# A change to a kernel

A Trainium2 kernel in Tile. Each change is traced through the code before it is run; then its result is given, and at the end why.

## The inputs

From the reference program:

~~~python
D_MODEL = 1024
BATCH = 1
SEQ = 1024
DEPTH = 2
CHUNK = 64
N_A_LAYERS = DEPTH // 2
N_B_LAYERS = DEPTH - N_A_LAYERS
A_HEADS = 8
A_HEAD_K = 128
A_HEAD_V = 128
A_QK_WIDTH = A_HEADS * A_HEAD_K
A_V_WIDTH = A_HEADS * A_HEAD_V
A_CONV = 4
A_CONV_WIDTH = 2 * A_QK_WIDTH + A_V_WIDTH
A_IN_WIDTH = 2 * A_QK_WIDTH + 2 * A_V_WIDTH + 2 * A_HEADS
B_HEADS = 16
B_HEAD_DIM = 64
B_WIDTH = B_HEADS * B_HEAD_DIM
LEFT_CHUNKS = 8
BAND = (LEFT_CHUNKS + 1) * CHUNK
REL_CLIP = 256
FFN_DIM = 2816
FFN_CONV = 3
EPS = 1e-6
NEG_INF = -1e30
kernel_name = "yoco_gdn_chunkattn_convffn"
_drawn_inputs = setup_inputs
def setup_inputs(seed: int = 0) -> dict:
    key = jax.random.key(seed)
    ks = jax.random.split(key, 22)
    def nrm(k, shape, scale):
        return jax.random.normal(k, shape, jnp.float32) * scale
    dt = jnp.exp(jax.random.uniform(ks[5], (N_A_LAYERS, A_HEADS), jnp.float32,
                                    minval=math.log(1e-3), maxval=math.log(1e-1)))
    return {
        "x": nrm(ks[0], (BATCH, SEQ, D_MODEL), 1.0),
        "a_norm": 1.0 + nrm(ks[1], (N_A_LAYERS, D_MODEL), 0.02),
        "a_w_in": nrm(ks[2], (N_A_LAYERS, D_MODEL, A_IN_WIDTH), D_MODEL ** -0.5),
        "a_conv": nrm(ks[3], (N_A_LAYERS, A_CONV, A_CONV_WIDTH), A_CONV ** -0.5),
        "a_A_log": jnp.log(jax.random.uniform(ks[4], (N_A_LAYERS, A_HEADS), jnp.float32, minval=1.0, maxval=16.0)),
        "a_dt_bias": dt + jnp.log(-jnp.expm1(-dt)),
        "a_out_norm": 1.0 + nrm(ks[6], (N_A_LAYERS, A_HEAD_V), 0.02),
        "a_w_out": nrm(ks[7], (N_A_LAYERS, A_V_WIDTH, D_MODEL), A_V_WIDTH ** -0.5),
        "kv_norm": 1.0 + nrm(ks[8], (D_MODEL,), 0.02),
        "w_kv": nrm(ks[9], (D_MODEL, 2 * B_WIDTH), D_MODEL ** -0.5),
        "b_norm": 1.0 + nrm(ks[10], (N_B_LAYERS, D_MODEL), 0.02),
        "b_w_q": nrm(ks[11], (N_B_LAYERS, D_MODEL, B_WIDTH), D_MODEL ** -0.5),
        "b_rel_bias": nrm(ks[12], (N_B_LAYERS, B_HEADS, 2 * REL_CLIP + 1), 0.1),
        "b_w_out": nrm(ks[13], (N_B_LAYERS, B_WIDTH, D_MODEL), B_WIDTH ** -0.5),
        "f_norm": 1.0 + nrm(ks[14], (DEPTH, D_MODEL), 0.02),
        "f_w_up": nrm(ks[15], (DEPTH, D_MODEL, 2 * FFN_DIM), D_MODEL ** -0.5),
        "f_conv": nrm(ks[16], (DEPTH, FFN_CONV, 2 * FFN_DIM), FFN_CONV ** -0.5),
        "f_conv_b": nrm(ks[17], (DEPTH, 2 * FFN_DIM), 0.01),
        "f_w_down": nrm(ks[18], (DEPTH, FFN_DIM, D_MODEL), FFN_DIM ** -0.5),
        "final_norm": 1.0 + nrm(ks[19], (D_MODEL,), 0.02),
    }
def setup_inputs(seed=0):
    import zlib
    import numpy as np
    out = dict(_drawn_inputs(seed))
    spreads = {}
    factors = {'a_out_norm': 4.458,
     'kv_norm': 8.0,
     'b_norm': 8.0,
     'b_rel_bias': 7.741,
     'f_norm': 2.961,
     'f_conv_b': 6.054,
     'final_norm': 2.838}
    for name, (base, spread) in spreads.items():
        noise = np.random.default_rng([zlib.crc32(name.encode()), seed]).standard_normal(out[name].shape)
        drawn = base * np.exp(spread * noise) if base else spread * noise
        out[name] = __import__('jax').numpy.asarray(drawn.astype(out[name].dtype))
    for name, factor in factors.items():
        out[name] = (out[name] * factor).astype(out[name].dtype)
    return out
~~~

## The kernel

This version passes the check below. Parts that the changes do not touch are left out, as marked.

~~~python
from collections import deque
from contextlib import ExitStack
import concourse.bass as bass
import concourse.tile as tile
from concourse import mybir
from concourse.masks import make_identity
from concourse._compat import with_exitstack
F32 = mybir.dt.float32
F32R = mybir.dt.float32r
I32 = mybir.dt.int32
AF = mybir.ActivationFunctionType
ALU = mybir.AluOpType
AX = mybir.AxisListType
P = 128
SEQ = 1024
KT = 8
HALF = 512
NH_A = 8
NH_B = 16
FP = 22
# ... lines 21 to 38 left out
):
    nc = tc.nc
    SB = dict(reuse_waits="tile")
    PS = dict(space=bass.MemoryType.PSUM, reuse_waits="tile")
    const = ctx.enter_context(tc.tile_pool(name="const", bufs=1))
    actp = ctx.enter_context(tc.tile_pool(name="actp", bufs=1))
# ... lines 45 to 69 left out
    epst = const.tile([P, 1], F32, name="epst")
# ... lines 71 to 79 left out
    def split_w(raw, shape, fold=None, on_act=False):
        n = 4 if fold is not None and not on_act else 1
        cut = [slice(i * shape[1] // n, (i + 1) * shape[1] // n) for i in range(n)]
# ... lines 83 to 89 left out
        hi = wp.tile(shape, F32R, name="whi", tag="whi")
        lo = wp.tile(shape, F32R, name="wlo", tag="wlo")
# ... lines 92 to 95 left out
    def load_w(src, c0, k0=0, nk=KT, w=P, fold=None, on_act=False):
# ... lines 97 to 100 left out
    def dense(ps, wt, wcol, rh, rl, ks, s, first=True, last=True):
        hi, lo = wt
# ... lines 103 to 109 left out
    def hs(s):
        return slice(s * HALF, (s + 1) * HALF)
# ... lines 112 to 174 left out
    def dense_gen(load, post):
        wt = load()
        for s in range(2):
            ps = pacc.tile([P, HALF], F32, name="acc", tag="acc", bufs=3)
            for i in range(KT):
                dense(ps, wt, 0, xh, xl, FULL[i : i + 1], s, first=i == 0, last=i == KT - 1)
                yield
            post(s, ps)
    def split_act(dst, src, s, k):
        nc.scalar.copy(dst[0][k][s], src)
        (nc.vector if k % 2 == 0 else nc.gpsimd).tensor_tensor(dst[1][k][s], src, dst[0][k][s].bitcast(F32), op=ALU.subtract)
    rsn = const.tile([P, 2, 8], F32, name="rsn")
    def sum_in_acts(s):
        return actp.tile([P, HALF], F32, name="nacc", tag=f"xl5_{s}")
    env = {"acc": sum_in_acts}
# ... lines 190 to 201 stand in the diff
        rs = rsn[:, s]
        nc.scalar.activation(rs, pss[:, 0:8], AF.Sqrt, scale=1.0 / SEQ, bias=epst)
# ... lines 204 to 220 stand in the diff
        def start():
            act_tiles((0, 1), acts)
            wv.mark("acts")
            for s in range(2):
                for k in range(soon):
                    early(k, s)
            return
            yield
        def go_on():
            begin()
            for k in range(soon, n):
# ... lines 232 to 234 left out
            yield
        def sums(jobs):
            jobs = [(wt, s, h[m][:, hs(s)], alloc(), m) for wt, m, s in jobs]
            begun = False
            for wt, s, hm, ps, m in jobs:
                begun = residual(m, s, hm, ps)
                if begun:
                    yield
            for i in range(n):
                for wt, s, hm, ps, m in jobs:
                    dense(ps, wt, 0, *acts, ks[i : i + 1], s, first=i == 0 and not begun, last=i == n - 1)
                    yield
            for wt, s, hm, ps, m in jobs:
                if begun:
                    nc.vector.tensor_copy(hm, ps)
                else:
                    nc.vector.tensor_tensor(hm, ps, hm, op=ALU.add)
        def first_parts():
            a, b = [load_w(w, m * P, nk=n) for m in range(2)]
            yield from sums([(a, 0, 0), (a, 0, 1), (b, 1, 0)])
            yield from sums([(b, 1, 1)])
        def part(m, halves):
            wt = load_w(w, m * P, nk=n)
            for s in halves:
                yield from sums([(wt, m, s)])
        def rest(s):
            w_ = 1024 // (KT - n)
            it = norm_steps(h, s, g, normed, keep=True)
            for c in range(KT - n):
                wt = load_w(w, c * w_, k0=n, nk=KT - n, w=w_)
                for m in range(c * w_ // P, (c + 1) * w_ // P):
                    ps = alloc()
                    dense(ps, wt, m * P - c * w_, *acts, [(k - n, k) for k in range(n, KT)], s)
                    yield
                    nc.vector.tensor_tensor(h[m][:, hs(s)], ps, h[m][:, hs(s)], op=ALU.add)
                    nc.sync.dma_start(out=d_r[m][:, hs(s)], in_=h[m][:, hs(s)])
                    next(it)
# ... lines 272 to 274 left out
            def go():
                t0 = wv.now
                next(it)
                yield
                wv.late.append((lambda: True, lambda: t0 + 3, it))
# ... lines 280 to 295 left out
    pacc = main_ps.enter_context(tc.tile_pool(name="pacc", bufs=3, **PS))
    pchain = main_ps.enter_context(tc.tile_pool(name="pchain", bufs=2, **PS))
    paux = main_ps.enter_context(tc.tile_pool(name="paux", bufs=3, **PS))
# ... lines 299 to 302 left out
    with ExitStack() as ph:
        wp = ph.enter_context(tc.tile_pool(name="wp0", bufs=2, **SB))
        dp = ph.enter_context(tc.tile_pool(name="dp", bufs=1, **SB))
# ... lines 306 to 311 left out
        dq = early_dp.enter_context(tc.tile_pool(name="dq", bufs=1, side="right", **SB))
# ... lines 313 to 333 left out
        def project(m, dst, key, need=()):
            dd = []
            def post(s, ps):
                if s == 0:
                    dd.append(dst())
                    dd.append(dp.tile([P, 4], F32, name="halo", tag="halo", bufs=2))
# ... lines 340 to 420 left out
        def invert_blocks(g):
            d_m, d_u = d_ms[g], d_us[g]
            B = dq.tile([64, 32, 32], F32, name="B", tag="B", bufs=1)
            tmp = dq.tile([64, 1024], F32, name="Btmp", tag="Btmp", bufs=1)
            nc.sync.dma_start(out=B, in_=d_m.rearrange("a s c b j i -> (a s c b) j i"))
            nc.gpsimd.memset(B.rearrange("p j i -> p (j i)")[:, 0:1024:33], 1.0)
            def column(i):
                t_ = tmp[:, 0 : i * i].rearrange("p (c j) -> p c j", c=i)
# ... lines 429 to 446 left out
        def merge(hd, s):
# ... lines 448 to 459 left out
            X = dp.tile([P, 4, 32], F32, name="X", tag="X", bufs=1)
# ... lines 461 to 571 left out
        def take_x(i):
            if i % 2 == 0:
                t_ = dp.tile([P, 2, SEQ], F32, name="xt", tag="kq", bufs=4)
                x_tiles.extend(t_[:, j] for j in range(2))
            nc.sync.dma_start(out=x_tiles[i], in_=x[i * P : (i + 1) * P, :])
        def norm_x(i):
            t_ = x_tiles[i]
            jk = dq.tile([P, SEQ], F32, name="xj", tag="vT", bufs=2)
# ... lines 580 to 661 left out
                    ps = pacc.tile([P, HALF], F32, name="acc", tag="acc", bufs=3)
# ... lines 663 to 702 left out
        def after(key, n):
            return lambda: wv.at[key] + n
# ... lines 705 to 723 left out
        ring = []
        def spare():
            if not ring:
                for _ in range(2):
                    t_ = dp.tile([P, 2, SEQ], F32, name="spare", tag="kq", bufs=4)
# ... lines 729 to 732 left out
        env["aux"] = lambda name: paux.tile([P, HALF], F32, name=name, tag="pa")
# ... lines 734 to 753 left out
        with tc.manual_schedule(engines={mybir.EngineType.PE}):
# ... lines 755 to 761 left out
            for _ in range((1, 1, 2, 0)[1]):
                gate_z(next(zs))
# ... lines 764 to 766 left out
            for g in range(4):
                if g < 2:
                    queue_kq(g + 2)
                    queue_v(g + 2)
                    for _ in range((1, 1, 2, 0)[2 + g]):
                        gate_z(next(zs))
                if g == 2:
                    for hd in zs:
                        gate_z(hd)
                    acts, normed, tails = queue_out(
                        a_w_out, h, 6, 6, d_r0, add_x, early_yz, wv.has(("chain", 2, 1)), lambda s: wv.has(("act", 6, s), ("act", 7, s)), g_f[:, 0],
                        lambda: pacc.tile([P, HALF], F32, name="acco", tag="acc", bufs=3),
# ... lines 779 to 783 left out
            for g in range(4):
                for s in range(2):
                    wv.until(wv.has(*[(w, hd, s) for w in ("prep", "merged") for hd in pair(g)]), *((2, 1.0, 0.8) if g + s == 0 else (1.4, 1.2, 1.2)))
                    for c in range(4 * s, 4 * s + 4):
                        its = [step(hd, c, st, *parts[hd, s], Us[hd, s]) for hd in pair(g)]
                        while its:
                            for it in list(its):
                                try:
                                    next(it)
                                except StopIteration:
                                    its.remove(it)
# ... lines 795 to 799 left out
    def two_tiles(wts, tail):
        pss = [[pacc.tile([P, HALF], F32, name="acc", tag="u", bufs=4) for _ in range(2)] for _ in wts]
        for s in range(2):
            for n, (ps, wt) in enumerate(zip(pss, wts)):
                for i in range(KT):
                    dense(ps[s], wt, 0, xh, xl, FULL[i : i + 1], s, first=i == 0, last=i == KT - 1)
                    if (n, i) in ((0, 6), (1, 3)):
                        next(tail, None)
            for _ in tail:
                pass
            yield pss
    def ffn(layer, h, hp, xs, tail, d_r, last):
        w_up, w_dn = f_w_up[layer], f_w_down[layer]
        sub, add = ALU.subtract, ALU.add
        tt = lambda eng, o, a, b, op: eng.tensor_tensor(o, a, b, op=op)
# ... lines 815 to 822 stand in the diff
            jobs.setdefault(max(i, 0), []).append((rank, f))
        def cut(src, ring):
            hi, lo = [wf.tile([P, HALF], F32R, name=ring + x, tag=ring + x, bufs=3 if ring == "u" else 2) for x in "hl"]
            nc.scalar.copy(hi, src)
            tt(nc.gpsimd, lo, src, hi.bitcast(F32), sub)
            return hi, lo
        def triple(ps, w, x, cw, first, last):
            mm(ps, w[0][:, cw], x[0], start=first, stop=False, skip_group_check=True)
            mm(ps, w[0][:, cw], x[1], start=False, stop=False, skip_group_check=True)
            mm(ps, w[1][:, cw], x[0], start=False, stop=last, skip_group_check=True)
        kc = [slice(k * P, (k + 1) * P) for k in range(4)]
        lo4, hi4 = range(4), range(4, 8)
        own = lambda ks, s: [(xs[0][k][s], xs[1][k][s]) for k in ks]
# ... lines 836 to 862 stand in the diff
            k0, m = 4 * (q % 10 - 1), j if q < 20 else FP + j
            nc.sync.dma_start(out=t_, in_=w_up[k0 * P : (k0 + 4) * P, m * P : (m + 1) * P].rearrange("(k p) m -> p k m", p=P))
            raw[j, q] = t_.rearrange("p k m -> p (k m)")
        def operand(j, n):
            a = lambda q: raw[j, q]
            if n == 7:
                tt(nc.vector, a(21), a(11), a(21), sub)
            elif n == 6:
                tt(nc.vector, a(21), a(22), a(21), sub)
            elif n == 5:
                tt(nc.vector, a(11), a(21), a(11), add)
            elif n == 3:
                tt(nc.vector, a(12), a(12), a(21), sub)
            ops[j, n] = cut(a({1: 11, 2: 12, 7: 21, 6: 21, 5: 11, 4: 22, 3: 12}[n]), "u")
        pre, conv_t, hid, keep, bank = {}, {}, {}, {}, {}
# ... lines 878 to 881 left out
        def taps(j, v, step, c0=0, c1=SEQ):
            w, m = cf[:, layer, FP * v + j, :], FP * v + j
            if (j, v) not in conv_t:
                conv_t[j, v] = tp.tile([P, SEQ], F32, name=("gate", "val")[v], tag=("gate", "val")[v])
            t_, p_ = conv_t[j, v], pre[j][v]
            if step == 0:
                nc.scalar.activation(t_[:, c0:c1], p_[:, c0:c1], AF.Identity, scale=w[:, 2:3], bias=cfb[:, layer, m : m + 1])
            else:
                a = max(c0, step)
                nc.vector.scalar_tensor_tensor(t_[:, a:c1], p_[:, a - step : c1 - step], w[:, 2 - step : 3 - step], t_[:, a:c1], op0=ALU.mult, op1=ALU.add)
        def silu(j, c0=0, c1=SEQ):
            nc.scalar.activation(conv_t[j, 0][:, c0:c1], conv_t[j, 0][:, c0:c1], AF.Silu)
        def gated(j, c0=0, c1=SEQ):
            tt(nc.vector, conv_t[j, 1][:, c0:c1], conv_t[j, 1][:, c0:c1], conv_t[j, 0][:, c0:c1], ALU.mult)
        def hidden(j, c0=0, c1=SEQ):
            if j not in hid:
                if j == FP - 1:
                    hid[j] = [fin.tile([P, SEQ], F32R, name=f"hid{i}", tag=f"hid{i}") for i in "hl"]
                else:
                    hid[j] = [hp.tile([P, SEQ], F32R, name=f"hid{i}", tag=f"h{layer + 1}_{2 * (j % 3) + n}") for n, i in enumerate("hl")]
            (hh, hl), v_ = hid[j], conv_t[j, 1]
            nc.scalar.copy(hh[:, c0:c1], v_[:, c0:c1])
            tt(nc.vector, hl[:, c0:c1], v_[:, c0:c1], hh[:, c0:c1].bitcast(F32), sub)
        def product(j, n):
# ... lines 906 to 908 left out
            for k in range(4):
                triple(bank[j, o], ops[j, n], X[n][k], kc[k], o == n and k == 0, k == 3)
        def after(j, n):
            p_ = bank[j, {2: 1, 4: 7, 3: 5}.get(n, n)]
            g_, v_ = new_pre(j)
            if n == 1:
                keep[j] = tp.tile([P, HALF], F32, name="keep", tag="keep", bufs=2)
                nc.scalar.copy(keep[j], p_)
            elif n == 6:
                tt(nc.vector, keep[j], p_, keep[j], add)
                keep[j, 7] = tp.tile([P, HALF], F32, name="keep7", tag="keep7")
                tt(nc.vector, keep[j, 7], bank[j, 7], keep[j], add)
            elif n == 5:
                tt(nc.vector, v_[:, HALF:SEQ], p_, keep[j, 7], add)
            elif n == 2:
                nc.scalar.copy(g_[:, 0:HALF], p_)
            elif n == 4:
                tt(nc.vector, v_[:, 0:HALF], p_, keep[j], add)
            elif n == 3:
                tt(nc.vector, g_[:, HALF:SEQ], p_, keep[j], add)
        pos, dpos = {}, {}
        def step(key, f):
            pos[key] = len(seq)
            seq.append(f)
        ops0 = {}
        first_ps = {}
        def plain(i):
            def f():
# ... lines 937 to 957 stand in the diff
                step((j, s + 1), lambda j=j, n=n: product(j, n))
                i = pos[j, s + 1]
                at(i - 2, lambda j=j, n=n: operand(j, n))
                due[i] = (j, n)
# ... lines 962 to 977 stand in the diff
        for q in (11, 12, 21, 22):
            load(0, q)
        for q in (11, 21, 22):
            load(1, q)
        at(0, lambda: [ops0.__setitem__((r, c), cut(raw[0, 10 * (r + 1) + c + 1], "d" if (r, c) == (1, 1) else "u")) for r, c in ((0, 0), (0, 1), (1, 0), (1, 1))], 0)
# ... lines 983 to 1003 stand in the diff
                lambda: (taps(FP - 1, 0, 2, c0, c1), silu(FP - 1, c0, c1), gated(FP - 1, c0, c1), hidden(FP - 1, c0, c1)),
# ... lines 1005 to 1011 stand in the diff
        at(end, half(0, HALF)[0], 2)
        at(end + 1, half(0, HALF)[1], 2)
# ... lines 1014 to 1027 stand in the diff
                nc.sync.dma_start(out=hr, in_=d_r[u])
            else:
                for c in range(2):
# ... lines 1031 to 1037 stand in the diff
                        x_ = [t_[:, hs(s)] for t_ in hid[2 * g + i]]
                        o = i * 256 + (u % 2) * P
                        triple(ps[:, hs(s)], w_, x_, slice(o, o + P), i == 0, i == 1)
                return
            for t in range(4):
                o_ = ps[:, t * 256 : (t + 1) * 256]
                if g == 0:
                    for c in range(2):
                        nc.tensor.matmul(o_[:, c * P : (c + 1) * P], hrs[g, u][:, c * HALF + t * P : c * HALF + (t + 1) * P], ident, is_transpose=True, start=t % 2 == 0 and c == 0, stop=False, skip_group_check=True)
            for t in range(4):
                o_ = ps[:, t * 256 : (t + 1) * 256]
                tk = slice((4 * (u % 2) + t) * P, (4 * (u % 2) + t + 1) * P)
                for i in range(2):
                    hh, hl = [x_[:, tk] for x_ in hid[2 * g + i]]
                    c = slice(i * 256, (i + 1) * 256)
                    mm(o_, hh, w_[0][:, c], start=i == 0 and g > 0, stop=False, skip_group_check=True)
                    mm(o_, hh, w_[1][:, c], start=False, stop=False, skip_group_check=True)
                    mm(o_, hl, w_[0][:, c], start=False, stop=i == 1, skip_group_check=True)
        def down_sum(g, u):
            hr = hrs[g, u]
            if g == 0 and layer == 1:
                nc.scalar.copy(hr, dps[g, u])
            else:
# ... lines 1061 to 1074 stand in the diff
            t_ = wf.tile([P, nk, w], F32, name="fr", tag=next(raws), bufs=2)
            nc.sync.dma_start(out=t_, in_=w_dn[k0 * P : (k0 + nk) * P, c0 : c0 + w].rearrange("(k p) m -> p k m", p=P))
            fw[key] = t_.rearrange("p k m -> p (k m)")
        k0 = 2 * NG
        fh, fps, norms = {}, {}, []
        n0 = len(seq)
        if layer == 0:
            order = [(0, m) for m in range(KT)] + [(1, m) for m in range(KT)]
            ring = lambda s, m: "d" if s == 0 and m in (3, 4) else "u"
            halves = {}
            def part(s, m, ks):
                def f():
                    if ks[0] == 0:
                        if s == 0 and m in (3, 4):
                            if not halves:
                                halves[0] = pacc.tile([P, SEQ], F32, name="pf", tag="d", bufs=2)
                            fps[s, m] = halves[0][:, hs(m - 3)]
                        else:
                            fps[s, m] = pacc.tile([P, HALF], F32, name="pf", tag="u", bufs=4)
                    for k in ks:
                        triple(fps[s, m], fw[s, m], [t_[:, hs(s)] for t_ in hid[k0 + k]], kc[k], k == 0, k == 3)
                return f
            def closing(s, m):
                def f():
                    tt(nc.vector, fh[m][:, hs(s)], fps[s, m], fh[m][:, hs(s)], add)
                    if m == 0:
                        norms.append(norm_steps(fh, s, None, last))
                    next(norms[s])
                    nc.sync.dma_start(out=d_h[m][:, hs(s)], in_=fh[m][:, hs(s)])
                    if s == 1:
                        for _ in range(1 if m < 2 else 2):
                            next(norms[0], None)
                return f
            for m in range(5):
                step(("f", 0, m, 0), part(0, m, range(3)))
            for m in range(5):
                step(("f", 0, m), part(0, m, range(3, 4)))
            for s, m in order[5:]:
# ... lines 1113 to 1120 stand in the diff
                    fh[m] = fin.tile([P, SEQ], F32, name=f"h{m}", tag=f"h{m}")
# ... lines 1122 to 1139 stand in the diff
                def f():
                    ps = fps[t] = pacc.tile([P, SEQ], F32, name="pf", tag="d", bufs=2)
                    for c in range(2):
                        for k in range(2):
                            hh, hl = [x_[:, t * P : (t + 1) * P] for x_ in hid[k0 + k]]
                            hi, lo = fw[k, c]
                            mm(ps[:, hs(c)], hh, hi, start=k == 0, stop=False)
# ... lines 1147 to 1165 stand in the diff
                for _, f in sorted(jobs.pop(i, ()), key=lambda j_: j_[0]):
                    f()
                if i < len(seq):
                    seq[i]()
        assert not jobs
        left.close()
        return right, norms[1] if norms else None
    main_ps.close()
    main_ps = ctx.enter_context(ExitStack())
    pacc = main_ps.enter_context(tc.tile_pool(name="pacc1", bufs=1, **PS))
    env["aux"] = lambda name: pacc.tile([P, SEQ], F32, name=name, tag="d", bufs=2)
    d_h = [dram.tile([P, SEQ], F32, name=f"d_h{k}") for k in range(KT)]
    xb = ([[None, None] for _ in range(KT)], [[None, None] for _ in range(KT)])
    ctx_f, tail0 = ffn(0, h, hp, normed, tails[0], d_r0, xb)
    ctx_o = ctx.enter_context(ExitStack())
    wp = ctx_o.enter_context(tc.tile_pool(name="wp1", bufs=2, **SB))
    xh, xl = xb
    first = two_tiles([load_w(w_kv, 0, fold=g_kv, on_act=True), load_w(b_w_q, 0, fold=g_b, on_act=True)], tail0)
    next(first)
    ctx_f.close()
    ctx_h.close()
    d_o = [dram.tile([P, SEQ], F32, name=f"d_o{k}") for k in range(KT)]
    with ExitStack() as ph:
        odd = ctx_o.enter_context(tc.tile_pool(name="bp1", bufs=1, **SB))
        bp = ph.enter_context(tc.tile_pool(name="bp", bufs=1, **SB))
        early_bp = ExitStack()
        even = early_bp.enter_context(tc.tile_pool(name="bp0", bufs=1, side="right", **SB))
# ... lines 1193 to 1200 left out
        def queue_kv(p):
            own = [(slice(64 * a, 64 * a + 64), slice(64 - 64 * a, 128 - 64 * a)) for a in range(2)]
            kv = kvs[p] = {}
            def post_k(s, ps):
                if s == 0:
                    kv["k"] = [(odd if p % 2 else even).tile([P, SEQ], F32R, name="kA", tag="kA", bufs=2) for _ in range(2)]
                c, kA = hs(s), kv["k"]
                for a, (r, r2) in enumerate(own):
                    nc.scalar.copy(kA[a][r, c], ps[r])
                    nc.vector.tensor_tensor(kA[a][r2, c], ps[r], kA[a][r, c].bitcast(F32), op=ALU.subtract)
            def post_q(s, ps):
                if s == 0:
                    kv["q"] = [(odd if p % 2 else even).tile([P, SEQ], F32R, name="qA", tag="qA", bufs=2) for _ in range(2)]
                    kv["ql"] = q_low(p % 2)
                c, qA, qL = hs(s), kv["q"], kv["ql"]
                for a, (r, r2) in enumerate(own):
                    nc.scalar.activation(qA[a][r, c], ps[r], AF.Copy, scale=0.125)
# ... lines 1218 to 1221 left out
            def turn(s, vt):
# ... lines 1223 to 1225 left out
                for a in range(2):
                    vs = kv["v"][a][:, 4 * s : 4 * s + 4, :]
                    src = pv[:, :, 64 * a : 64 * a + 64]
# ... lines 1229 to 1248 left out
        def bias_tile(hd):
            b = bp.tile([P, 640], F32, name="bt", tag="bt", bufs=3)
            src = bass.AP(b_bias.tensor, b_bias.offset + hd * 767, [[1, P], [1, 640]])
# ... lines 1252 to 1255 left out
        def scores(a, t, kA, qA, qL, bt):
# ... lines 1257 to 1261 left out
            k0 = (t - nk + 1) * P
# ... lines 1263 to 1275 left out
        def attend(a, tp, kv, sc, oT, more, tail):
# ... lines 1277 to 1324 left out
            for b0 in range(0, len(blocks), 2):
                bl = blocks[b0 : b0 + 2]
                p_ = turn(bl)
# ... lines 1328 to 1331 left out
                tail = lambda b0=b0, bl=bl, p_=p_: apply(b0, bl, *p_)
            last = tail
            def end():
# ... lines 1335 to 1337 left out
        def units():
            for p in range(8):
                oT = (odd if p % 2 else even).tile([P, SEQ], F32, name="oT", tag="oT", bufs=1)
                bts = [bias_tile(2 * p)]
                for a, tp in [(i % 2, i // 2) if p == 7 else (i // 4, i % 4) for i in range(8)]:
                    if a == len(bts):
                        bts.append(bias_tile(2 * p + 1))
                    yield p, a, tp, oT, bts[a]
        def score_steps(u, sc):
            p, a, tp, _, bt = u
# ... lines 1348 to 1355 left out
        env["aux"] = lambda name: pB.tile([P, HALF], F32, name=name, tag="pt", bufs=2)
# ... lines 1357 to 1371 left out
        def last_act(oT, s):
# ... lines 1373 to 1375 left out
            yield
        wv = Weave()
        queue_kv(0)
        main_ps.close()
        pB = ph.enter_context(tc.tile_pool(name="pB", bufs=1, **PS))
        pacc = ph.enter_context(tc.tile_pool(name="paccB", bufs=1, **PS))
        with tc.manual_schedule(engines={mybir.EngineType.PE}):
            for p in range(1, 8):
                queue_kv(p)
            acts, normed, tails = queue_out(
                b_w_out, h, 7, 6, d_r1, add_h, early_o, wv.has(("o", 5)), lambda s: wv.has(("act", s)), g_f[:, 1],
                lambda: pacc.tile([P, HALF], F32, name="acco", tag="acc", bufs=3),
                begin, wv.has(("o", 6)), 4, 3)
            ahead = deque()
            us = units()
            def look():
                u = next(us, None)
                if u is not None:
                    sc = []
                    ahead.append((u, sc))
                    return score_steps(u, sc)
                return iter(())
            for _ in range(2):
                for _ in look():
                    wv.fill(2)
            tail = None
            while ahead:
                (p, a, tp, oT, _), sc = ahead.popleft()
# ... lines 1404 to 1406 left out
                def more():
                    i = next(hook)
                    if i < 6 and (1, 0, 1, 0, 0, 0)[i]:
                        next(steps, None)
                    wv.fill((1.8, 1, 2, 1.7, 2.2, 1)[min(i, 5)])
                tail = attend(a, tp, kvs[p], sc, oT, more, tail)
                def close(tail=tail, p=p, a=a, tp=tp, oT=oT):
                    tail()
                    if p == 7 and a == 1 and tp % 2 == 1:
                        wv.late.append((wv.has("acts"), lambda: 0, last_act(oT, tp // 2)))
                    if p < 7 and (a, tp) == (1, 3):
                        nc.sync.dma_start(out=d_o[p], in_=oT)
                        wv.mark(("o", p))
                tail = close
                for _ in steps:
                    more()
            tail()
            wv.until(lambda: not (wv.dense or wv.short or wv.late), 3)
    ctx_o.close()
    pacc = ctx.enter_context(tc.tile_pool(name="pacc2", bufs=1, **PS))
# ... lines 1427 to 1442 stand in the diff
def _lay(i):
    import numpy as np
    def colv(a, n):
        return np.asarray(a).reshape(n, P).T
    c = [
        np.asarray(i["a_conv"])[0].reshape(4, 24, P).transpose(2, 1, 0).reshape(P, -1),
        np.asarray(i["f_conv"]).reshape(2, 3, 44, P).transpose(3, 0, 2, 1).reshape(P, -1),
        np.asarray(i["f_conv_b"]).reshape(2, 44, P).transpose(2, 0, 1).reshape(P, -1),
        colv(i["a_norm"], 8),
        colv(i["f_norm"], 16),
# ... lines 1453 to 1459 left out
    bias = np.pad(rb, ((0, 0), (0, 639 - 256)), mode="edge")[:, 256 - 127 :]
    d = {
# ... lines 1462 to 1469 left out
        "b_bias": bias,
# ... lines 1471 to 1474 left out
def kernel(**inputs):
# ... lines 1476 to 1483 left out
    for name, a in laid.items():
        arrays[f"in_{name}_dram"] = a
        args.append(nc.dram_tensor(f"in_{name}_dram", a.shape, _mybir.dt.from_np(a.dtype), kind="ExternalInput").ap())
# ... lines 1487 to 1491 left out
~~~

## The check

Each version is built for the chip and then run in the instruction-level simulator with its race detector on. The run must end, and the outputs must be finite and agree with the reference within bounds. A version can fail by a data race, a semaphore race, a deadlock, NaN or inf, wrong values, a read of memory that it has not written, or a refusal by the build. The simulator fills memory that was never written with NaN and refuses most reads of bytes that still belong to an earlier tile. Tile gives a tile its slot at its first write; tiles of one tag take their slots in the order in which the code first writes them, while other ready work may be reordered; a deadlock over slots is found when the kernel is built.

## Change 1, to the kernel above

~~~diff
--- before.py
+++ after.py
@@ -190,12 +190,15 @@
     hp = wp = None
     def norm_steps(h, s, g, dst, keep=False):
         acc = env["acc"](s)
+        before = None
         for k in range(KT):
             sq = acc if k == 0 else env["tmp"]()
             nc.scalar.activation(sq, h[k][:, hs(s)], AF.Square)
-            if k > 0:
-                nc.vector.tensor_tensor(acc, acc, sq, op=ALU.add)
-            yield
+            if before is not None:
+                nc.vector.tensor_tensor(acc, acc, before, op=ALU.add)
+            before = sq if k > 0 else None
+            yield
+        nc.vector.tensor_tensor(acc, acc, before, op=ALU.add)
         pss = env["aux"]("pss")
         for t in range(4):
             mm(pss[:, 2 * t : 2 * t + 2], acc[:, t * P : (t + 1) * P], ones[:, 0:2], start=True, stop=True)
@@ -204,17 +207,25 @@
         nc.vector.reciprocal(rs, rs)
         yield
         act_tiles((s,), dst)
+        def low(t_, k):
+            eng = (nc.gpsimd if k < 4 else nc.vector) if keep and s == 1 else (nc.vector if k % 2 == 0 else nc.gpsimd)
+            eng.tensor_tensor(dst[1][k][s], t_, dst[0][k][s].bitcast(F32), op=ALU.subtract)
         psb = env["aux"]("psb")
         for t in range(4):
             mm(psb[:, t * P : (t + 1) * P], rs[:, 2 * t : 2 * t + 1].broadcast_to([P, P]), ident, start=True, stop=True)
+        before = None
         for k in range(KT):
             t_ = h[k][:, hs(s)] if keep else env["tmp"]()
             if g is None:
                 nc.vector.tensor_tensor(t_, psb[:, 0:HALF], h[k][:, hs(s)], op=ALU.mult)
             else:
                 nc.vector.scalar_tensor_tensor(t_, h[k][:, hs(s)], g[:, k : k + 1], psb[:, 0:HALF], op0=ALU.mult, op1=ALU.mult)
-            split_act(dst, t_, s, k)
-            yield
+            nc.scalar.copy(dst[0][k][s], t_)
+            if before is not None:
+                low(*before)
+            before = t_, k
+            yield
+        low(*before)
     wv = None
     def queue_out(w, h, n, soon, d_r, residual, early, start_need, late_need, g, alloc, begin, begin_need, both, delay):
         ks = FULL[:n]
@@ -815,8 +826,9 @@
         d_hu = [dram.tile([P, SEQ], F32, name=f"d_hu{layer}_{u}") for u in range(KT)]
         left, right = ExitStack(), ExitStack()
         tp = left.enter_context(tc.tile_pool(name=f"ft{layer}", bufs=1, **SB))
-        wf = left.enter_context(tc.tile_pool(name=f"fw{layer}", bufs=1, **SB))
-        xt = right.enter_context(tc.tile_pool(name=f"xt{layer}", bufs=1, side="right", **SB))
+        wf = right.enter_context(tc.tile_pool(name=f"fw{layer}", bufs=1, side="right", **SB))
+        ctx_x = ExitStack()
+        xt = ctx_x.enter_context(tc.tile_pool(name=f"xt{layer}", bufs=1, **SB))
         NG = 9 if layer == 0 else 10
         seq, jobs = [], {}
         def at(i, f, rank=1):
@@ -836,27 +848,38 @@
         more = lambda n: [tuple(xt.tile([P, HALF], F32R, name=f"x{n}{i}{k}", tag=f"x{n}{i}{k}") for i in "hl") for k in range(4)]
         X = {1: own(lo4, 0), 2: own(hi4, 0)}
         b = lambda k, s: h[k][:, hs(s)]
-        def split(n, k, src):
-            d = X[n][k]
-            nc.scalar.copy(d[0], src)
-            tt(nc.vector if k % 2 else nc.gpsimd, d[1], src, d[0].bitcast(F32), sub)
-        def sums32():
+        def high(n, k, src):
+            nc.scalar.copy(X[n][k][0], src)
+        def low(n, k, src, eng):
+            tt(eng, X[n][k][1], src, X[n][k][0].bitcast(F32), sub)
+        def sums3():
             for k in range(4):
                 tt(nc.vector, b(k, 1), b(4 + k, 1), b(k, 1), sub)
+        def sums2():
+            for k in range(4):
                 tt(nc.vector, b(k, 0), b(k, 1), b(k, 0), add)
-                split(6, k, b(k, 0))
-        def sums3():
+                high(6, k, b(k, 0))
+        def lows2():
             for k in range(4):
-                X[7].append(tuple(actp.tile([P, HALF], F32R, name=f"x7{i}{k}", tag=f"x{i}{k}_1") for i in "hl"))
-                split(7, k, b(k, 1))
-        def sums41():
+                low(6, k, b(k, 0), nc.vector)
+        def parts3():
+            X[7] = [tuple(actp.tile([P, HALF], F32R, name=f"x7{i}{k}", tag=f"x{i}{k}_1") for i in "hl") for k in range(4)]
+            for k in range(4):
+                high(7, k, b(k, 1))
+            for k in range(4):
+                low(7, k, b(k, 1), nc.vector if k % 2 else nc.gpsimd)
+        def sums1():
+            for k in range(4):
+                tt(nc.vector, b(4 + k, 1), b(4 + k, 1), b(k, 0), sub)
+                high(5, k, b(4 + k, 1))
+            for k in range(4):
+                low(5, k, b(4 + k, 1), nc.vector)
+        def sums4():
             for k in range(4):
                 tt(nc.vector, b(4 + k, 0), b(4 + k, 0), b(k, 0), sub)
-                tt(nc.vector, b(k, 0), b(4 + k, 1), b(k, 0), sub)
-                split(5, k, b(k, 0))
-        def sums4():
+                high(4, k, b(4 + k, 0))
             for k in range(4):
-                split(4, k, b(4 + k, 0))
+                low(4, k, b(4 + k, 0), nc.gpsimd if k % 2 else nc.vector)
         raw, ops = {}, {}
         def load(j, q):
             t_ = wf.tile([P, 4, P], F32, name=f"r{q}", tag=f"r{q}", bufs=1 if q == 12 else 2)
@@ -937,21 +960,20 @@
                 s, r, c = ((0, 0, 0), (0, 0, 1), (0, 1, 0), (0, 1, 1), (1, 0, 0), (1, 1, 0), (1, 0, 1), (1, 1, 1))[i]
                 if c == 0:
                     first_ps[s, r] = pacc.tile([P, HALF], F32, name="pu0", tag="u", bufs=4)
-                if i == 3:
-                    next(tail)
                 if i == 4:
-                    for _ in tail:
-                        pass
-                    X[7], X[3] = [], own(hi4, 1)
+                    X[3] = own(hi4, 1)
                 x_ = own((lo4, hi4)[c], s)
                 for k in range(4):
                     triple(first_ps[s, r], ops0[r, c], x_[k], kc[k], c == 0 and k == 0, c == 1 and k == 3)
-                    if i == 1 and k == 2:
+                    if (i, k) == (0, 3):
                         next(tail)
+                    if (i, k) == (1, 1):
+                        for _ in tail:
+                            pass
             return f
         for i in range(8):
             step((0, i), plain(i))
-        spread = lambda n, lo: [lo + (i * n) // 8 for i in range(8)]
+        units = lambda g: (0, 2, 4, 6, 1, 3, 5, 7) if g == 9 else range(KT)
         due = {}
         for j in range(1, FP):
             for s, n in enumerate((1, 7, 2, 6, 5, 4, 3) if j == 1 else (1, 7, 6, 5, 2, 4, 3)):
@@ -962,16 +984,16 @@
                 t_ = 7 * j + s
                 for g in range(NG):
                     t0 = 7 * (2 * g + 2) + 6
-                    offs = [0, 2, 3, 5, 6, 8, 9, 11] if g < 9 else [1, 3, 5]
-                    for u, o in enumerate(offs):
+                    offs = [0, 2, 3, 5, 6, 8, 9, 11] if g < 9 else [0, 2, 3, 5, 6]
+                    for u, o in zip(units(g), offs):
                         if t_ == t0 + o and j < FP:
                             step(("d", g, u), lambda g=g, u=u: down(g, u))
         for g in range(NG):
-            for u in range(KT):
+            for u in units(g):
                 if ("d", g, u) not in pos:
                     step(("d", g, u), lambda g=g, u=u: down(g, u))
         for i, (j, n) in due.items():
-            at(i + 1, lambda j=j, n=n: after(j, n), 0)
+            at(i + 1 if (j, n) != (1, 2) else i + 4, lambda j=j, n=n: after(j, n), 0)
         end = pos[FP - 1, 7]
         def nx(j, s):
             return pos[j + 1, s] if j + 1 < FP else end + s
@@ -983,21 +1005,23 @@
         for i, (s, r) in ((2, (0, 0)), (4, (0, 1)), (7, (1, 0)), (8, (1, 1))):
             at(i, lambda s=s, r=r: nc.scalar.copy(new_pre(0)[r][:, hs(s)], first_ps[s, r]), 0)
         X[6], X[5], X[4] = more("t2"), more("t1"), more("t4")
-        at(5, sums32, 0)
-        at(6, sums3, 0)
-        at(7, sums41, 0)
+        at(2, sums3, 1)
+        at(3, sums2, 1)
+        at(4, lows2, 1)
+        at(6, parts3, 2)
+        at(7, sums1, 2)
         at(8, sums4, 2)
         at(5, lambda: load(1, 12), 3)
         for j in range(1, FP - 1):
             for q, s in ((21, 2), (11, 3), (22, 4), (12, 7)):
                 at(pos[j, s], lambda j=j, q=q: load(j + 1, q), 3)
         for j in range(FP - 1):
-            at(pos[j, 7] if j else 9, lambda j=j: (taps(j, 1, 0), taps(j, 1, 1)), 2)
-            at(nx(j, 1) if j else 9, lambda j=j: (taps(j, 1, 2), taps(j, 0, 0)), 2)
-            at(nx(j, 2) if j else 10, lambda j=j: taps(j, 0, 1), 2)
-            at(nx(j, 3) if j else 11, lambda j=j: (taps(j, 0, 2), silu(j)), 2)
-            at(nx(j, 4), lambda j=j: gated(j), 2)
-            at(nx(j, 5), lambda j=j: hidden(j), 2)
+            at(pos[j, 7] if j else 10, lambda j=j: (taps(j, 1, 0), taps(j, 1, 1)), 2)
+            at(nx(j, 1) if j else 11, lambda j=j: (taps(j, 1, 2), taps(j, 0, 0)), 2)
+            at(nx(j, 2) if j else 11, lambda j=j: taps(j, 0, 1), 2)
+            at(nx(j, 3) if j else 12, lambda j=j: (taps(j, 0, 2), silu(j)), 2)
+            at(nx(j, 4) if j else 13, lambda j=j: gated(j), 2)
+            at(nx(j, 5) if j else 13, lambda j=j: hidden(j), 2)
         def half(c0, c1):
             return (
                 lambda: (taps(FP - 1, 1, 0, c0, c1), taps(FP - 1, 1, 1, c0, c1), taps(FP - 1, 1, 2, c0, c1), taps(FP - 1, 0, 0, c0, c1), taps(FP - 1, 0, 1, c0, c1)),
@@ -1005,7 +1029,7 @@
             )
         def open_fin():
             nonlocal fin
-            right.close()
+            ctx_x.close()
             fin = right.enter_context(tc.tile_pool(name=f"fin{layer}", bufs=1, side="right", **SB))
         fin = None
         at(end + 1, open_fin, 0)
@@ -1014,14 +1038,17 @@
         at(end + 2, lambda: (half(HALF, SEQ)[0](), half(HALF, SEQ)[1]()), 2)
         dops, hrs, dps, draw = {}, {}, {}, {}
         turns = iter(range(999))
-        def new_hr():
+        def new_hr(held):
+            if held:
+                return fin.tile([P, SEQ], F32, name="hr", tag="hr", bufs=3)
             return hp.tile([P, SEQ], F32, name="hr", tag=f"h{layer + 1}_{6 + next(turns) % 2}")
-        def load_dn(g, p_):
+        def load_dn(g, u):
+            p_ = u // 2
             t_ = wf.tile([P, 2, 256], F32, name="dr", tag="dr", bufs=2)
             nc.sync.dma_start(out=t_, in_=w_dn[2 * g * P : (2 * g + 2) * P, p_ * 256 : (p_ + 1) * 256].rearrange("(k p) m -> p k m", p=P))
-            draw[g, p_] = t_.rearrange("p k m -> p (k m)")
+            draw[g, u] = t_.rearrange("p k m -> p (k m)")
         def load_h(g, u):
-            hr = hrs[g, u] = new_hr()
+            hr = hrs[g, u] = new_hr(g == 9 and u in (3, 5, 7))
             if g > 0:
                 nc.sync.dma_start(out=hr, in_=d_hu[u])
             elif layer == 0:
@@ -1031,7 +1058,7 @@
                     nc.sync.dma_start(out=hr[:, hs(c)], in_=d_r[u // 2 * 2 + c][:, hs(u % 2)])
         def down(g, u):
             ps = dps[g, u] = pacc.tile([P, SEQ], F32, name="pd", tag="d", bufs=2)
-            w_ = dops[g, u // 2]
+            w_ = dops[g, u]
             if layer == 0:
                 for s in range(2):
                     for i in range(2):
@@ -1061,14 +1088,18 @@
                 tt(nc.vector, hr, dps[g, u], hr, add)
             nc.sync.dma_start(out=d_hu[u], in_=hr)
         for g in range(NG):
-            for u in range(KT):
+            prev = None
+            for u in units(g):
                 i = pos["d", g, u]
-                if u % 2 == 0:
-                    at(i - 5, lambda g=g, u=u: load_dn(g, u // 2), 3)
-                    at(i - 2, lambda g=g, u=u: dops.__setitem__((g, u // 2), cut(draw[g, u // 2], "d")), 1)
-                prev = pos["d", g, u - 1] + 1 if u else i - 3
-                at(prev, lambda g=g, u=u: load_h(g, u), 4)
+                if prev is None or prev // 2 != u // 2:
+                    at(i - 5, lambda g=g, u=u: load_dn(g, u), 3)
+                    at(i - 1 if g == 9 else i - 2, lambda g=g, u=u: dops.__setitem__((g, u), cut(draw[g, u], "d")), -1 if g == 9 else 1)
+                else:
+                    at(i, lambda g=g, u=u, prev=prev: dops.__setitem__((g, u), dops[g, prev]), 1)
+                t_ = pos["d", g, prev] + 1 if prev is not None else i - 3
+                at(end + 1 if g == 9 and u in (3, 5, 7) else t_, lambda g=g, u=u: load_h(g, u), 4)
                 at(i + 1, lambda g=g, u=u: down_sum(g, u), 0)
+                prev = u
         raws = iter([f"r{q}" for q in (11, 21, 22)] * 99)
         fw = {}
         def load_last(key, k0, nk, c0, w):
@@ -1113,8 +1144,8 @@
                 step(("f", s, m), part(s, m, range(4)))
             for n, (s, m) in enumerate(order):
                 i = pos.get(("f", s, m, 0), pos["f", s, m])
-                at(n0 - 3 + n if n < 5 else i - 5, lambda s=s, m=m: load_last((s, m, "r"), k0, 4, m * P, P), 3)
-                at(i - 2, lambda s=s, m=m: fw.__setitem__((s, m), cut(fw[s, m, "r"], ring(s, m))))
+                at((n0 - 4, n0 - 3, n0 - 2, n0 - 5, n0 - 5)[n] if n < 5 else i - 5, lambda s=s, m=m: load_last((s, m, "r"), k0, 4, m * P, P), 3)
+                at(end - 1 if ring(s, m) == "d" else i - 2, lambda s=s, m=m: fw.__setitem__((s, m), cut(fw[s, m, "r"], ring(s, m))), -1)
                 at(pos["f", s, m] + 1, closing(s, m), 0)
             def fin_h():
                 for m in range(KT):
@@ -1122,18 +1153,23 @@
                 for s in range(2):
                     for m in range(KT):
                         nc.sync.dma_start(out=fh[m][:, hs(s)], in_=d_hu[m][:, hs(s)])
-                env["tmp"] = lambda: fin.tile([P, HALF], F32, name="nt", tag="nt", bufs=3)
+                rooms = [(fin, "nt", 2), (wf, "dr", 2), (wf, "r12", 1), (fin, "nt", 2), (wf, "dr", 2)]
+                def tmp():
+                    rooms.append(rooms.pop(0))
+                    pool, tag, n = rooms[-1]
+                    return pool.tile([P, HALF], F32, name="nt", tag=tag, bufs=n)
+                env["tmp"] = tmp
                 env["acc"] = lambda s: fin.tile([P, HALF], F32, name="nacc", tag="nacc")
                 env["aux"] = lambda name: pacc.tile([P, SEQ], F32, name=name, tag="d", bufs=2)
             at(end + 1, fin_h, 3)
         else:
             def prep_last(k, c):
-                hi, lo = [fin.tile([P, HALF], F32R, name=f"f{x}", tag=f"f{x}{k}{c}") for x in "hl"]
+                hi, lo = [actp.tile([P, HALF], F32R, name=f"f{x}{k}{c}", tag=f"x{x}{2 * k + c}_0") for x in "hl"]
                 nc.scalar.copy(hi, fw[k, c])
                 tt(nc.gpsimd, lo, fw[k, c], hi.bitcast(F32), sub)
                 fw[k, c] = hi, lo
             def load_t(t):
-                fh[t] = fin.tile([P, SEQ], F32, name="ht", tag="ht", bufs=3)
+                fh[t] = fin.tile([P, SEQ], F32, name="ht", tag="ht", bufs=4)
                 for p_ in range(4):
                     nc.sync.dma_start(out=fh[t][:, p_ * 256 : (p_ + 1) * 256], in_=d_hu[2 * p_ + t // 4][:, t % 4 * 256 : (t % 4 + 1) * 256])
             def tile_of(t):
@@ -1147,19 +1183,26 @@
                             mm(ps[:, hs(c)], hh, lo, start=False, stop=False)
                             mm(ps[:, hs(c)], hl, hi, start=False, stop=k == 1)
                 return f
+            its = {}
             def closing(t):
                 def f():
                     for c in range(2):
                         tt(nc.vector, fh[t][:, hs(c)], fps[t][:, hs(c)], fh[t][:, hs(c)], add)
-                    last(t, fh[t], fin)
+                    its[t] = last(t, fh[t], fin)
+                    next(its[t])
+                    if t > 0:
+                        next(its[t - 1], None)
+                    if t == KT - 1:
+                        next(its[t], None)
                 return f
             for t in range(KT):
                 step(("f", t), tile_of(t))
             for n, (k, c) in enumerate(((0, 0), (1, 0), (0, 1), (1, 1))):
-                at(end - 1 + n, lambda k=k, c=c: load_last((k, c), k0 + k, 1, c * HALF, HALF), 3)
-                at(end + 3 + n // 2, lambda k=k, c=c: prep_last(k, c))
+                at(end - 2 + n, lambda k=k, c=c: load_last((k, c), k0 + k, 1, c * HALF, HALF), 3)
+                at(end + 1 + n, lambda k=k, c=c: prep_last(k, c), -1)
+            at(end + 1, lambda: last(None, None, fin), 3)
             for t in range(KT):
-                at(pos["f", t] - 2 if t > 1 else n0 - 1, lambda t=t: load_t(t), 4)
+                at(pos["f", t] - 2 if t > 3 else n0 - 2, lambda t=t: load_t(t), 4)
                 at(pos["f", t] + 1, closing(t), 0)
         with tc.manual_schedule():
             for i in range(len(seq) + 8):
@@ -1427,16 +1470,20 @@
     env["aux"] = lambda name: pacc.tile([P, SEQ], F32, name=name, tag="d", bufs=2)
     g_fin = []
     def norm_out(t, ht, fin):
-        if not g_fin:
+        if t is None:
             g_fin.append(fin.tile([P, SEQ], F32, name="g_fin", tag="g_fin"))
             nc.sync.dma_start(out=g_fin[0], in_=rows[:, 16:].broadcast_to([P, SEQ]))
-        ss = fin.tile([P, 2], F32, name="ss", tag="ss", bufs=2)
-        nc.scalar.activation(fin.tile([P, SEQ], F32, name="jk", tag="jk"), ht, AF.Square, accum_out=ss[:, 0:1])
-        nc.scalar.activation(ss[:, 1:2], ss[:, 0:1], AF.Sqrt, scale=1.0 / SEQ, bias=epst)
-        nc.vector.reciprocal(ss[:, 1:2], ss[:, 1:2])
-        for i in range(2):
-            nc.vector.scalar_tensor_tensor(ht[:, hs(i)], ht[:, hs(i)], ss[:, 1:2], g_fin[0][:, hs(i)], op0=ALU.mult, op1=ALU.mult)
-            nc.sync.dma_start(out=out[t * P : (t + 1) * P, hs(i)], in_=ht[:, hs(i)])
+            return
+        def go():
+            ss = fin.tile([P, 2], F32, name="ss", tag="ss", bufs=3)
+            nc.scalar.activation(fin.tile([P, SEQ], F32, name="jk", tag="jk"), ht, AF.Square, accum_out=ss[:, 0:1])
+            nc.scalar.activation(ss[:, 1:2], ss[:, 0:1], AF.Sqrt, scale=1.0 / SEQ, bias=epst)
+            yield
+            nc.vector.reciprocal(ss[:, 1:2], ss[:, 1:2])
+            for i in range(2):
+                nc.vector.scalar_tensor_tensor(ht[:, hs(i)], ht[:, hs(i)], ss[:, 1:2], g_fin[0][:, hs(i)], op0=ALU.mult, op1=ALU.mult)
+                nc.sync.dma_start(out=out[t * P : (t + 1) * P, hs(i)], in_=ht[:, hs(i)])
+        return go()
     ctx_f, _ = ffn(1, h, hp, normed, tails[0], d_r1, norm_out)
     ctx_f.close()
     ctx_h.close()
~~~

### Trace

1. Hunks in order.
 - `norm_steps`: the add of `sq` and the low parts lag one step; `low` picks its engine.
 - Pools: `wf` moves to the right side under `right`; `xt` moves to the left under `ctx_x`.
 - Strassen sums split up and moved to jobs 2, 3, 4, 6, 7, 8; `X[5]` now comes from `b(4 + k, 1)`.
 - `plain`: the tail runs at (0,3) and (1,1).
 - `units(9)` reordered with five offsets; `after(1, 2)` at i+4; the j=0 taps later.
 - `open_fin` closes `ctx_x`; `hr` gets 3 slots in `fin`.
 - `load_dn`/`dops` keyed by u; cut times and ranks changed.
 - Layer 0 last loads, `tmp` rooms; layer 1 `prep_last` in `actp`, `ht` bufs 4, `norm_out` a generator.

2. `norm_steps` arithmetic. k=0 writes acc and leaves `before` None; k=1 adds nothing and holds sq1; k=2 adds sq1; k=7 adds sq6; sq7 is added after the loop. Seven adds, as before. Yields: 8, 1, 8, unchanged. Low parts: k=0..6 in the loop, k=7 after it. Every consumer of a tail exhausts it (`for _ in tail: pass`), so low(7) is emitted. Gpsimd operands there are SBUF only.

3. Does anything move outside a pool's life? `rest` takes 8 `next(it)`, stopping at the yield after k=7. The add of sq7 then falls in the ninth `next`. If the handed-over tail rests there, that ninth `next` is in `ffn` at (0,3), after the phase pools have closed. acc is in `actp` and safe; where `env["tmp"]` put sq7 is in left-out lines, as is the hand-over of the tail. In queue terms the VectorE add needs only the earlier ScalarE square and the add before it, and no VectorE instruction of `ffn` stands ahead of it, so a slot reuse in `ffn` that waits for it would not cycle. This stays open, unsettled by the printed lines.

4. Layer 0 `nacc`, one slot. `closing(1, 0)` starts norms[1], whose Square writes the new acc and waits for norms[0]'s last acc readers, emitted just after: VectorE add, then PE `pss`. The add needs sq7 from an earlier ScalarE instruction and the PE needs the add. Neither needs the blocked Square, so there is no cycle.

5. `tmp` rooms. The five entries give slots nt, dr, r12, nt, dr, so tmp n reuses the slot of n−5. norms[0] takes 1..7. At m=1: tmp8 (norms[1]), tmp9 (norms[0]). m=2: 10, 11, 12, reading 8, 9, 11. m=3: 13, 14, 15 reuse 8, 9, 10; 10 is read by the add issued with 13. m=4: 16, 17, 18 reuse 11, 12, 13, and 13 is read with 16. m=5: 19, 20 reuse 14, 15. All are read earlier in the code. Sizes: 512 floats against [P,2,256] and [P,4,128], equal. `wf` closes with `right` only at `ctx_f.close()`, after `next(first)` has drained the tail.

6. Pool order. Left: `tp`, then `xt`; `ctx_x.close()` precedes `left.close()`. Right: `wf`, then `fin`; `right` unwinds in reverse. `xt` is 3×8×2 = 48 KiB. Layer 0 `fin`: 32+8+4+2 = 46 KiB. Layer 1: hid 8, ht 16, g_fin 4, jk 4, hr 12, plus ss: about 44 KiB. Both fit the freed room. `wp1` now stands beside `wf` (12+8+12+2+4 = 38 KiB), but `tp` has gone; the exact total depends on left-out tiles.

7. Tail before sums. The tail rewrites `h[k]` half 1 with `keep`; it ends inside seq[1], and `sums3` is a job at 2. Values: b(k,1)=h(4+k,1)−h(k,1); b(k,0)+=b(k,1); X6=b(k,0); X7=b(k,1); X5=b(4+k,1)−b(k,0), the old formula; X4=b(4+k,0)−b(k,0) with b(k,0) intact. First reads for j=1: n=7 at 9, n=6 at 11, n=5 at 12, n=4 at 13; writes at 6, 4, 7, 8. X7 takes the half-1 low-k `actp` slots, whose matmuls are i=4 and 5; `parts3` at 6 is after them. b(4+k,1) has no later operand reader, since X3 is a separate `actp` tile.

8. `after(1, 2)` at 14. Positions for j=1: n=1:8, 7:9, 2:10, 6:11, 5:12, 4:13, 3:14. Bank (1,1) has its last read in the copy at 14, ahead of (2,1) at 15. Gate taps of j=0 run at 11, 11, 12 and value taps at 10, 11; v(1) is first written at 13 and g(1) at 14, so even one slot each suffices. gated then hidden at 13 keep insertion order; taps(1,1) starts at 14. Each of these writes finds its predecessor's reads issued.

9. g=9, layer 1. Let p be the first down. Downs: u0 p, u2 p+3, u4 p+5, u6 p+8, u1 p+10, end p+11, u3 p+12, u5 p+13, u7 p+14, n0 p+15. Loads at i−5, cuts at i−1, `dr` two slots. L5 at p+8 reuses L1's slot, read only at p+9; L7 at p+9 reuses L3's, read at p+11. Could the stalled sync queue cycle? Cut1 needs L1 (p+5) and the d slot of u4 (matmul p+5). Cut3, rank −1, precedes `down_sum(9,1)` at p+11, whose `load_h` stands behind L7; it needs L3 and the slot of u6 (p+8). Nothing before either cut waits on a later DMA, so both drain.

10. Held `hr`: `load_h` at end+1 rank 4, `fin` opened at rank 0. Sums at p+13, 14, 15. `load_t(0..3)` at p+13 read even u, last stored at p+9. `load_t(4)` at p+17 reads odd u, last stored at p+15. ht slot 0: t0's output is emitted in `closing(1)` at n0+2 rank 0, before `load_t(4)` at rank 4. The last closing advances its[6] and its[7]; all eight are stored. g_fin is loaded at end+1.

11. `prep_last` uses `xh0_0`..`xl3_0`, X[1]'s tiles, last multiplied by product (21,1) at p+1; writes start at p+12. Its loads are at p+9..p+12 (rank 3), each preps three jobs later. Keys match.

12. Layer 0 last loads, n0=end+1. m3, m4 at n0−5 and their d cuts at end−1. r21 for m2 at n0−2 takes j=21's slot after operand 3 reads it at n0−3. u ring: f0 at end−1 replaces n=2's, product end−2; f1 at end replaces n=4's, product end−1; f2 at end+1 replaces n=3's, product end. For g<9, u=1 copies `dops[g, 0]` at i before seq[i].

13. Weighing: no fault follows from printed lines. The riskiest new access is sq7, read in the ninth `next`; in layer 0's own norm, `wf` staying in `right` until `ctx_f.close()` closes it, while the phase tails rest on unseen lines. For the sync queue, the tightest place is cut3, and by step 9 it drains. A pass is expected; should it fail, a build refusal over the late tile access or space is likeliest.

Verdict before the run: it passes the check (chance of passing: 75 in 100).

### Result

The version passed the check. It also gave the right result on a Trainium2 chip.

## Why change 1 passed

A near version deadlocked:

~~~text
DeadlockException: Deadlock detected!
Tile ht_25289 (needed by I-25290, InstDMACopy from kernel.py::1174) is waiting for a slot of tag 'ht' (without tag= or offset=, a tile's tag is its name) of pool 'fin1' (bufs=4); all of that tag's slots are held by ht_25188, ht_25193, ht_25198, ht_25203.
Tile pf_25429 (needed by I-25430, InstMatmult from kernel.py::1182) is waiting for a slot of tag 'd' of pool 'pacc2' (bufs=2); all of that tag's slots are held by pf_25381, pf_25405.
If the tiles on a line above must be live at the same time, raise bufs= for their tag or give some of them another tag.
  line 1535, in kernel: with _tile.TileContext(nc) as tc:
~~~

From that version to this one:

~~~diff
--- before.py
+++ after.py
@@ -1203,5 +1203,5 @@
             at(end + 1, lambda: last(None, None, fin), 3)
             for t in range(KT):
-                at(max(pos["f", t] - 3, n0) if t > 3 else n0 - 2, lambda t=t: load_t(t), 4)
+                at(pos["f", t] - 2 if t > 3 else n0 - 2, lambda t=t: load_t(t), 4)
                 at(pos["f", t] + 1, closing(t), 0)
         with tc.manual_schedule():
~~~

The tightest place is the four-slot `ht` ring in layer 1. For t below 7, `closing(t)` emits only the first half of its own `norm_out` generator. The reciprocal, the multiply and the output DMAs that release ht t come from `next(its[t - 1], None)` one closing later. So ht 0 is released by DMAs emitted in `closing(1)`, at n0 + 2, rank 0.

This version puts `load_t(4)` at `pos["f", 4] - 2` = n0 + 2, rank 4, after them. For every t above 3, `load_t(t)` shares its job with `closing(t - 3)`, which emits the output of t − 4.

The near version used `max(pos["f", t] - 3, n0)`, which gives n0 + 1 for t = 4. Under `tc.manual_schedule()` the load then stands on the sync queue ahead of ht 0's output DMAs. It waits for one of the four `ht` slots, and the output DMAs that would free any of them all stand behind it on that queue.

The message names `ht_25289` waiting with all four slots held. The second line is likely the consequence: the adds of `closing(4)` wait for ht 4, so two `pf` tiles stay held and the next cannot start.

The rule comes from the code and the message: on a queue kept in written order, a write to a reused slot must come after every instruction of that same queue on which the slot's release depends. No program was built from the near version, so nothing reached a chip.

The trace in hindsight. The forecast was right. Step 10 decided it: "t0's output is emitted in `closing(1)` at n0+2 rank 0, before `load_t(4)` at rank 4". Recounted, with n0 = p+15, both are in job p+17 and the rank orders them; one job earlier is the near version's deadlock. Step 13 named sq7 and cut3 as the tightest places instead of this ring.

Step 3 left open where sq7 lives and how the tail is handed over; the pass settles that no failure arises there. Step 6's full space total, step 8's bank order and step 11's `actp` tags rest partly on left-out lines; the successful build settles the space.

To carry over. When a change delays the instructions that release a tile (here by making the output a generator advanced one closing later) or moves a prefetch, compare job and rank of the load that reuses the slot with those of the last release on the same in-order queue, at the first reuse.
